# A change to a kernel

A Trainium2 kernel in raw Bass for eight cores. Each change is traced through the code before it is run; then its result is given, and at the end why.

## The inputs

From the reference program:

~~~python
D_MODEL = 1024
BATCH = 8
SEQ = 4096
DEPTH = 1
CHUNK = 64
N_LEFT_CHUNKS = 8
BAND = (N_LEFT_CHUNKS + 1) * CHUNK
D_MIX = D_MODEL
D_ATTN = D_MIX // 2
HEAD_DIM = 64
N_HEADS = D_ATTN // HEAD_DIM
D_POOL = D_MIX - D_ATTN
POOL_WINDOWS = (2, 4, 8, 16)
N_POOL_GROUPS = len(POOL_WINDOWS)
POOL_GROUP_DIM = D_POOL // N_POOL_GROUPS
REL_CLIP = 128
N_REL = 2 * REL_CLIP + 1
D_FF = 2816
D_IN = 3 * D_ATTN + D_POOL
EPS = 1e-6
NEG_INF = -1e30
def setup_inputs(seed: int = 0) -> dict:
    key = jax.random.key(seed)
    ks = jax.random.split(key, 20)
    f32 = jnp.float32
    L = DEPTH
    def nrm(k, shape, fan_in):
        return jax.random.normal(k, shape, f32) * fan_in ** -0.5
    def gain(k, shape):
        return 1.0 + 0.1 * jax.random.normal(k, shape, f32)
    return {
        "x": jax.random.normal(ks[0], (BATCH, SEQ, D_MODEL), f32),
        "ffn1_norm": gain(ks[1], (L, D_MODEL)),
        "ffn1_w_gate": nrm(ks[2], (L, D_MODEL, D_FF), D_MODEL),
        "ffn1_w_up": nrm(ks[3], (L, D_MODEL, D_FF), D_MODEL),
        "ffn1_w_down": nrm(ks[4], (L, D_FF, D_MODEL), D_FF),
        "mix_norm": gain(ks[5], (L, D_MODEL)),
        "w_in": nrm(ks[6], (L, D_MODEL, D_IN), D_MODEL),
        "q_norm": gain(ks[7], (L, HEAD_DIM)),
        "k_norm": gain(ks[8], (L, HEAD_DIM)),
        "rel_bias": 0.5 * jax.random.normal(ks[9], (L, N_HEADS, N_REL), f32),
        "pool_w": nrm(ks[10], (L, N_POOL_GROUPS, POOL_GROUP_DIM, POOL_GROUP_DIM), POOL_GROUP_DIM),
        "pool_scale": gain(ks[11], (L, D_POOL)),
        "w_out": nrm(ks[12], (L, D_MIX, D_MODEL), D_MIX),
        "ffn2_norm": gain(ks[13], (L, D_MODEL)),
        "ffn2_w_gate": nrm(ks[14], (L, D_MODEL, D_FF), D_MODEL),
        "ffn2_w_up": nrm(ks[15], (L, D_MODEL, D_FF), D_MODEL),
        "ffn2_w_down": nrm(ks[16], (L, D_FF, D_MODEL), D_FF),
        "final_norm": gain(ks[17], (L, D_MODEL)),
    }
~~~

## The kernel

This version passes the check below. Parts that the changes do not touch are left out, as marked.

~~~python
import numpy as np
from contextlib import ExitStack
import concourse.bass as bass
import concourse.mybir as mybir
from concourse.bass_utils import run_bass_kernel_spmd
F32 = mybir.dt.float32
BF16 = mybir.dt.bfloat16
ALU = mybir.AluOpType
AF = mybir.ActivationFunctionType
AX = mybir.AxisListType
D = 1024
DFF = 2816
NFC = DFF // 128
NDC = D // 128
T = 512
NR = 5
EPS = 1e-6
POOL_W = (2, 4, 8, 16)
G1, GM, G2, GF, QG, KG, PSC = 0, 8, 16, 24, 32, 33, 34
GCOL = {"N1": G1, "NM": GM, "N2": G2, "NF": GF}
MASKED = -30000.0
N_REL = 257
COLS = {"g1": 4096, "d1": 2816, "in": 4096, "out": 4096, "g2": 4096, "d2": 2816}
HELD = 6
def stages(NT):
    out = [dict(kind="NX", norm=("N1", 0))]
    out.append(dict(kind="GU", f=1, t=0, fin=[], sq=[(("N1", 1), 10)]))
    out.append(dict(kind="D", f=1, t=0, norm=("N1", 1)))
    out.append(dict(kind="GU", f=1, t=1, fin=[(("NM", 0), 2)], sq=[]))
    out.append(dict(kind="P", t=0, norm=None))
    out.append(dict(kind="DA", f=1, t=1, a=0, norm=None, hold=True))
    out.append(dict(kind="W", t=0))
    out.append(dict(kind="DT", f=1, t=1, norm=("N2", 0)))
    for i in range(1, NT):
        more = i + 1 < NT
        fin, sq = [(("NM", i), 2)], [(("N1", i + 1), 10)] if more else []
        if i == 1:
            fin, sq = [(("NM", 1), 9)], [(("NM", 1), 0), (("N1", 2), 13)]
        out.append(dict(kind="GU", f=2, t=i - 1, fin=fin, sq=sq))
        out.append(dict(kind="P", t=i, norm=("N1", i + 1) if more else None))
        out.append(dict(kind="DA", f=2, t=i - 1, a=i, norm=("N1", i + 1) if more else None, hold=not more))
        if more:
            out.append(dict(kind="GU", f=1, t=i + 1, fin=[(("NF", i - 1), 2)], sq=[]))
            out.append(dict(kind="W", t=i))
            out.append(dict(kind="D", f=1, t=i + 1, norm=("N2", i)))
        else:
            out.append(dict(kind="W", t=i))
            out.append(dict(kind="DT", f=2, t=i - 1, norm=("N2", i)))
            out.append(dict(kind="GU", f=2, t=i, fin=[(("NF", i - 1), 9)], sq=[(("NF", i - 1), 0)]))
            out.append(dict(kind="D", f=2, t=i, norm=None))
    out.append(dict(kind="NX", norm=("NF", NT - 1)))
    return out
def build_program(S):
    NT = S // T
    nc = bass.Bass("TRN2", target_bir_lowering=False, dynamic_dma_scratch_size=8192)
    dt = nc.dram_tensor
    x_h = dt("x", [NT, 128, NDC * T], F32, kind="ExternalInput").ap()
# ... lines 58 to 71 left out
    y_h = dt("y", [NT, 128, NDC * T], F32, kind="ExternalOutput").ap()
    plan = stages(NT)
    norm_no, h_slot, h_reader = {}, {}, {}
    gu_no, d_no = {}, {}
    units, first_unit = [], {}
    n_gu = n_d = 0
    for s_, st_ in enumerate(plan):
        k = st_["kind"]
        first_unit[s_] = len(units)
# ... lines 81 to 83 left out
            gu_no[s_] = n_gu
            n_gu += 1
            units += [("g%d" % st_["f"], u) for u in range(11)]
            for nm, _ in st_["sq"]:
                norm_no[nm] = len(norm_no)
            h_reader[("N1" if st_["f"] == 1 else "N2", st_["t"])] = ("GU", gu_no[s_])
        if k in ("D", "DA"):
            d_no[s_] = n_d
            n_d += 1
            held = k == "DA" and st_["hold"]
            units += [("d%d" % st_["f"], u) for u in range(HELD if held else 8)]
            if not held:
                norm_no[("NM" if st_["f"] == 1 else "NF", st_["t"])] = len(norm_no)
# ... lines 97 to 105 left out
    h_before, last = {}, {}
    for nm in sorted((n for n in norm_no if n[0] != "NF"), key=norm_no.get):
        h_slot[nm] = len(h_slot) % 2
        h_before[nm] = last.get(h_slot[nm])
        last[h_slot[nm]] = nm
    landed = {n: 16 * (n // NR + 1) for n in range(len(units))}
    whole = [st_["norm"] for st_ in plan if st_["kind"] in ("NX", "DT")]
    def whole_before(q):
        return sum(norm_no[nm] < q for nm in whole)
    def a_units(i):
        return 16 if i == 0 else 20
    def a_base(i):
        return 0 if i == 0 else 16 + 20 * (i - 1)
    def a_unit(i, n):
        per = a_units(i) // 4
        return n // per, (4, 0, 1, 2, 3)[n % per]
    def pair_end(i, n):
        return n % (a_units(i) // 4) == a_units(i) // 4 - 1
    def steps(i):
        per = a_units(i) // 4
        parts = [(0, 1), (2, 3)] if per == 4 else [(0, 1), (2, 3), (4,)]
        units_ = [tuple(per * hp + u for u in part) for hp in range(4) for part in parts]
        sizes = {0: (18, 11), NT - 1: (14, 8, 7)}.get(i, (20, 12, 8))
        out = [(7, units_[0], ())]
        for k, weigh in enumerate(units_):
            out.append((sizes[k % len(parts)], units_[k + 1] if k + 1 < len(units_) else (), weigh))
        out.append(((HELD if i in (0, NT - 1) else 8) * NFC - sum(o[0] for o in out), (), ()))
        return out
    def chunks_done(i, k):
        g = [o[0] for o in steps(i)]
        return range(sum(g[:k]) // NFC, sum(g[:k + 1]) // NFC)
    with ExitStack() as es:
        E = es.enter_context
        sb = lambda name, shape, dtype: E(nc.sbuf_tensor(name, shape, dtype))
        wr = sb("wr", [128, NR, 4096], BF16)
        xt = sb("xt", [128, 3, NDC, T], F32)
        hT = sb("hT", [128, 2, NDC, T], BF16)
        hid = sb("hid", [128, NFC, T], BF16)
        kT = sb("kT", [128, 4, 2 * T], BF16)
        V = sb("V", [128, 8, 4, 3, 64], BF16)
        qn = sb("qn", [128, 4, T], BF16)
        tab = sb("tab", [128, 8, 320], F32)
        PT = sb("PT", [128, 4, 2, T], BF16)
# ... lines 149 to 154 left out
        nsq = sb("nsq", [128, 2, T], F32)
        nacc = sb("nacc", [128, 2, T], F32)
        split = sb("split", [128, 3, T], BF16)
        onesb = sb("onesb", [128, 128], BF16)
        rstd = sb("rstd", [128, 2, T], F32)
        sq = sb("sq", [128, 2, T], BF16)
        rr = sb("rr", [128, 2, T], F32)
        prm = sb("prm_s", [128, 48], F32)
        epsc = sb("epsc", [128, 2], F32)
        onesf = sb("onesf", [128, 128], F32)
        bdiag = sb("bdiag", [128, 128], BF16)
        poolw = sb("poolw_s", [128, 4, 128], BF16)
        invc = sb("invc_s", [128, 4, 16], F32)
        gd = sb("gd", [128, 8], F32)
        ps = E(nc.psum_tensor("ps", [128, 4096], F32))
        rows = xt[:, 2].rearrange("p c t -> p (c t)")[:, 0:136 + 8 * N_REL]
        sem = lambda name: E(nc.semaphore(name))
        s_prm, s_c, s_c16 = sem("prm"), sem("const"), sem("const16")
        s_w0 = sem("w0_first")
        s_w = [sem(f"w{s}") for s in range(NR)]
        s_x0 = [sem(f"x0_{c}") for c in range(4)]
        s_x = [sem(f"x{b}") for b in range(3)]
        s_y = [sem(f"y{b}") for b in range(3)]
        p_gate, p_up, p_down = sem("p_gate"), sem("p_up"), sem("p_down")
# ... lines 179 to 182 left out
        a_nsq, a_nln, a_rstd = sem("a_nsq"), sem("a_nln"), sem("a_rstd")
        v_set, v_guard = sem("v_set"), sem("v_guard")
        g_set = sem("g_set")
        v_hid, v_res, v_mres = sem("v_hid"), sem("v_res"), sem("v_mres")
        v_add, v_h, v_split = sem("v_add"), sem("v_h"), sem("v_split")
        v_tree, v_dT, v_qk, v_bias, v_o = sem("v_tree"), sem("v_dT"), sem("v_qk"), sem("v_bias"), sem("v_o")
        block = E(nc.Block())
        bank = lambda b: ps[:, b * 512:(b + 1) * 512]
        SETUP = 5
        TREE = (2, 3, 4, 5)
        def wslot(n, cols):
            return wr[:, n % NR, 0:cols]
        def w_sem(n):
            return s_w[n % NR]
        def freed(n):
            s_ = max(s for s in first_unit if first_unit[s] <= n and plan[s]["kind"] not in ("NX",))
            st_, k = plan[s_], n - first_unit[s_]
            if st_["kind"] == "GU":
                return p_up, 22 * gu_no[s_] + 2 * k + 2
            if st_["kind"] in ("D", "DA"):
                return p_down, 8 * d_no[s_] + k + 1
            if st_["kind"] == "DT":
                return p_down, 8 * d_no[s_] + HELD + k + 1
            if st_["kind"] == "P":
                return ((p_u, 4 * st_["t"] + 4), (p_qk, 8 * st_["t"] + 4), (p_qk, 8 * st_["t"] + 8),
                        (p_v, 4 * st_["t"] + 4))[k]
            return p_out, 8 * st_["t"] + 4 * k + 4
        def h_done(nm):
            kind, k = h_reader[nm]
            return (p_up, 22 * k + 22) if kind == "GU" else (p_v, 4 * k + 4)
        def tensor_program(e):
            def token_sums(nm):
                q = norm_no[nm]
                if q >= 1:
                    e.wait_ge(a_nln, q)
                if nm in whole:
                    e.wait_ge(v_add, 7 * q + 7)
                    e.matmul(bank(7), lhsT=onesf[:], rhs=nacc[:, q % 2, :], start=True, stop=True).then_inc(p_sum, 1)
                else:
                    for k in range(3):
                        e.wait_ge(v_split, 5 * (q - whole_before(q)) + (1, 3, 5)[k])
                        ins = e.matmul(bank(7), lhsT=onesb[:], rhs=split[:, k, :], start=(k == 0), stop=(k == 2))
                    ins.then_inc(p_sum, 1)
            def gate_up(s_, st_):
                g, n0 = gu_no[s_], first_unit[s_]
                nm = ("N1" if st_["f"] == 1 else "N2", st_["t"])
                h, q = hT[:, h_slot[nm]], norm_no[nm]
                before = plan[s_ - 1]["kind"]
                if before not in ("NX", "DT"):
                    e.wait_ge(v_h, 8 * q + 8)
                prev_d = [d for s, d in d_no.items() if s < s_]
                prev_a = [p["a"] for p in plan[:s_] if p["kind"] == "DA"]
                j0 = 0
                if before == "NX":
                    w = wslot(n0, 4096).rearrange("p (m c f) -> p m c f", m=2, c=NDC)
                    e.wait_ge(s_w0, 16)
                    for c in range(NDC):
                        if c == NDC // 2:
                            e.wait_ge(w_sem(n0), landed[n0])
                        e.wait_ge(v_h, 8 * q + c + 1)
                        for j in range(2):
                            ins = e.matmul(bank(j), lhsT=w[:, 0, c, j * 128:j * 128 + 128], rhs=h[:, c, :], start=(c == 0),
                                           stop=(c == NDC - 1))
                            if c == NDC - 1:
                                ins.then_inc(p_gate, 1)
                            ins = e.matmul(bank(2 + j), lhsT=w[:, 1, c, j * 128:j * 128 + 128], rhs=h[:, c, :],
                                           start=(c == 0), stop=(c == NDC - 1))
                            if c == NDC - 1:
                                ins.then_inc(p_up, 1)
                    j0 = 2
                for j in range(j0, NFC):
                    n = n0 + j // 2
                    w = wslot(n, 4096).rearrange("p (m c f) -> p m c f", m=2, c=NDC)
                    lo = (j % 2) * 128
                    if j >= 2:
                        e.wait_ge(a_silu, 22 * g + j - 1)
                    elif prev_d:
                        e.wait_ge(v_res, 8 * max(prev_d) + 7 + j)
                    if j % 2 == 0:
                        e.wait_ge(w_sem(n), landed[n])
                    for c in range(NDC):
                        if j == 0 and before == "DT":
                            e.wait_ge(v_h, 8 * q + c + 1)
                        ins = e.matmul(bank(j % 2), lhsT=w[:, 0, c, lo:lo + 128], rhs=h[:, c, :], start=(c == 0),
                                       stop=(c == NDC - 1))
                    ins.then_inc(p_gate, 1)
                    if j >= 2:
                        e.wait_ge(v_hid, 22 * g + j - 1)
                    elif prev_a:
                        e.wait_ge(v_o, 8 * max(prev_a) + 7 + j)
                    for c in range(NDC):
                        ins = e.matmul(bank(2 + j % 2), lhsT=w[:, 1, c, lo:lo + 128], rhs=h[:, c, :], start=(c == 0),
                                       stop=(c == NDC - 1))
                    ins.then_inc(p_up, 1)
                    for fin, j1 in st_["fin"]:
                        if j == j1:
                            token_sums(fin)
            def down_mm(s_, m):
                dc, fc = divmod(m, NFC)
                n = first_unit[s_] + (dc - HELD if plan[s_]["kind"] == "DT" else dc)
                w = wslot(n, 2816).rearrange("p (c f) -> p c f", f=128)
                if fc == 0:
                    e.wait_ge(w_sem(n), landed[n])
                    if dc >= 2:
                        e.wait_ge(v_res, 8 * d_no[s_] + dc - 1)
                if dc == 0:
                    g = max(gu_no[s] for s in gu_no if s < s_)
                    if fc == 0:
                        e.wait_ge(a_silu, 22 * g + 22)
                    e.wait_ge(v_hid, 22 * g + fc + 1)
                ins = e.matmul(bank(dc % 2), lhsT=w[:, fc, :], rhs=hid[:, fc, :], start=(fc == 0), stop=(fc == NFC - 1))
                if fc == NFC - 1:
                    ins.then_inc(p_down, 1)
            def down(s_, st_):
                for m in range(8 * NFC):
                    down_mm(s_, m)
                    if m == NFC + 10 and st_["norm"] is not None:
                        token_sums(st_["norm"])
            def down_held(s_, st_):
                for m in range(HELD * NFC, 8 * NFC):
                    down_mm(s_, m)
                    if m == HELD * NFC + 14:
                        token_sums(st_["norm"])
            def projections(s_, st_):
                i, n0 = st_["t"], first_unit[s_]
# ... lines 308 to 311 left out
                h = hT[:, h_slot[nm]]
                e.wait_ge(v_h, 8 * norm_no[nm] + 8)
                g = max(gu_no[s] for s in gu_no if s < s_)
                for fu in range(4):
                    n = n0
                    w = wslot(n, 4096).rearrange("p (k c f) -> p k c f", k=4, c=NDC)
                    if fu == 0:
                        e.wait_ge(w_sem(n), landed[n])
                    if fu >= 2:
                        e.wait_ge(a_u, 4 * i + fu - 1)
# ... lines 322 to 331 left out
                def head_sums(r):
                    if r >= 2:
                        e.wait_ge(a_ln, 8 * i + r - 1)
                    elif r == 1 and st_["norm"] is not None:
                        e.wait_ge(a_nln, norm_no[st_["norm"]] + 1)
                    e.wait_ge(a_sq, 8 * i + r + 1)
                    e.matmul(bank(6 + r % 2), lhsT=bdiag[:], rhs=sq[:, r % 2, :], start=True, stop=True).then_inc(p_ones, 1)
# ... lines 339 to 367 left out
            def pooled(i, g):
                if g >= 2:
                    e.wait_ge(a_pool, 4 * i + g - 1)
                else:
                    e.wait_ge(a_ln, 8 * i + 7 + g)
                e.wait_ge(v_dT, 4 * i + g + 1)
                e.matmul(bank(6 + g % 2), lhsT=poolw[:, g, :], rhs=apT[:, 4 + g, :], start=True, stop=True).then_inc(p_pool, 1)
            def score_blocks(i, b):
                own, prev = i % 2, (i + 1) % 2
                if b == 4:
                    return [(own, 0, 0, 512)]
                if b == 3:
                    return [(prev, 3, 0, 512)]
                out = [(own, b + 1, (b + 1) * 128, 512)]
                return out if i == 0 else [(prev, b, 0, (b + 1) * 128)] + out
# ... lines 383 to 426 left out
            def out_projection(s_, st_):
                i, n0 = st_["t"], first_unit[s_]
                e.wait_ge(v_o, 8 * i + 6)
                e.wait_ge(a_pool, 4 * i + 4)
                def out_mm(dc, fc, first, last):
                    w = wslot(n0 + dc // 4, 4096).rearrange("p (k c f) -> p k c f", k=4, c=8)
                    ins = e.matmul(bank(4 + dc % 3), lhsT=w[:, dc % 4, fc, :], rhs=apT[:, fc, :], start=first, stop=last)
                    if last:
                        ins.then_inc(p_out, 1)
                e.wait_ge(w_sem(n0), landed[n0])
                for dc in range(2):
                    for fc in (4, 5, 6, 7, 0, 1, 2):
                        out_mm(dc, fc, fc == 4, False)
                e.wait_ge(v_o, 8 * i + 8)
                for dc in range(2):
                    out_mm(dc, 3, False, True)
                for dc in range(2, NDC):
                    if dc == 4:
                        e.wait_ge(w_sem(n0 + 1), landed[n0 + 1])
                    if dc >= 3:
                        e.wait_ge(v_mres, 8 * i + dc - 2)
                    for fc in range(8):
                        out_mm(dc, fc, fc == 0, fc == 7)
            e.wait_ge(v_set, 3)
            for s_, st_ in enumerate(plan):
                if st_["kind"] == "NX":
                    token_sums(st_["norm"])
                elif st_["kind"] == "GU":
                    gate_up(s_, st_)
                elif st_["kind"] == "D":
                    down(s_, st_)
                elif st_["kind"] == "DT":
                    down_held(s_, st_)
                elif st_["kind"] == "P":
                    projections(s_, st_)
                elif st_["kind"] == "DA":
                    down_attention(s_, st_)
                else:
                    out_projection(s_, st_)
        def scalar_program(e):
            def square(nm, c):
                q, t = norm_no[nm], nm[1]
                if c == 0:
                    if q >= 2:
                        e.wait_ge(p_sum, q - 1)
                    dst = nacc[:, q % 2, :]
                else:
                    m = 7 * q + c - 1
                    if m >= 2:
                        e.wait_ge(v_add, m - 1)
                    dst = nsq[:, m % 2, :]
                e.activation(out=dst, in_=xt[:, t % 3, c, :], func=AF.Square).then_inc(a_nsq, 1)
            def root(nm):
                q = norm_no[nm]
                e.wait_ge(p_sum, q + 1)
                if q >= 2:
                    e.wait_ge(v_h, 8 * (q - 1))
                e.activation(out=rstd[:, q % 2, :], in_=bank(7), func=AF.Ln, scale=1.0 / D,
                             bias=epsc[:, 0:1]).then_inc(a_nln, 1)
                e.wait_ge(a_nln, q + 1)
                e.activation(out=rstd[:, q % 2, :], in_=rstd[:, q % 2, :], func=AF.Exp, scale=-0.5).then_inc(a_rstd, 1)
            def gate_up(s_, st_):
                g = gu_no[s_]
                for j in range(NFC):
                    e.wait_ge(p_gate, 22 * g + j + 1)
                    if 22 * g + j >= 2:
                        e.wait_ge(v_hid, 22 * g + j - 1)
                    e.activation(out=sg[:, j % 2, :], in_=bank(j % 2), func=AF.Silu).then_inc(a_silu, 1)
                    for nm, j1 in st_["fin"]:
                        if j == j1 + 2:
                            root(nm)
                    for nm, j1 in st_["sq"]:
                        if j == j1 and nm[0] == "N1":
                            e.wait_ge(s_x[nm[1] % 3], 16 * (nm[1] // 3 + (nm[1] % 3 != 0)))
                        if j1 <= j < j1 + NDC:
                            square(nm, j - j1)
            def down_held(s_, st_):
                root(st_["norm"])
            def square_chunk(s_, st_, dc):
                e.wait_ge(v_res, 8 * d_no[s_] + dc + 1)
                square(("NM" if st_["f"] == 1 else "NF", st_["t"]), dc)
            def down(s_, st_):
                if st_["f"] == 2:
                    e.activation(out=epsc[:, 1:2], in_=epsc[:, 0:1], func=AF.Ln)
                for dc in range(NDC):
                    square_chunk(s_, st_, dc)
                    if dc == 0 and st_["norm"] is not None:
                        root(st_["norm"])
            def projections(s_, st_):
                i = st_["t"]
                for fu in range(4):
                    e.wait_ge(p_u, 4 * i + fu + 1)
                    if 4 * i + fu >= 2:
                        e.wait_ge(v_dT, 4 * i + fu - 1)
                    e.activation(out=ub[:, fu % 2, 16:16 + T], in_=bank(4 + fu % 2), func=AF.Copy).then_inc(a_u, 1)
                    if fu == 0 and st_["norm"] is not None:
                        root(st_["norm"])
                def head_root(r):
                    n = 8 * i + r
                    e.wait_ge(p_ones, n + 1)
                    if r >= 2:
                        e.wait_ge(v_qk, n - 1)
                    elif i > 0:
                        e.wait_ge(v_o, 8 * i)
                    e.activation(out=rr[:, r % 2, :], in_=bank(6 + r % 2), func=AF.Ln, scale=1.0 / 64,
                                 bias=epsc[:, 0:1]).then_inc(a_ln, 1)
                    e.wait_ge(a_ln, n + 1)
                    e.activation(out=rr[:, r % 2, :], in_=rr[:, r % 2, :], func=AF.Exp, scale=-0.5).then_inc(a_rr, 1)
                def values(ts):
                    e.wait_ge(p_v, 4 * i + ts + 1)
                    e.activation(out=V[:, 4 * (i % 2) + ts, :, 0:3:2, :],
                                 in_=bank(4 + ts % 2).rearrange("p (a e d) -> p a e d", a=4, e=2),
                                 func=AF.Copy).then_inc(a_v, 1)
                def pooled(g):
                    e.wait_ge(p_pool, 4 * i + g + 1)
                    e.activation(out=apT[:, 4 + g, :], in_=bank(6 + g % 2), func=AF.Copy,
                                 scale=prm[:, PSC + g:PSC + g + 1]).then_inc(a_pool, 1)
                for fq in range(8):
                    e.wait_ge(p_qk, 8 * i + fq + 1)
                    if 8 * i + fq >= 2:
                        e.wait_ge(p_ones, 8 * i + fq - 1)
                    e.activation(out=sq[:, fq % 2, :], in_=bank(fq % 4), func=AF.Square).then_inc(a_sq, 1)
                    if fq >= 1:
                        head_root(fq - 1)
                values(0)
                head_root(7)
                for ts in range(1, 4):
                    values(ts)
                    pooled(ts - 1)
                pooled(3)
            def exp_scores(i, n):
                hp, b = a_unit(i, n)
                k = a_base(i) + n
                e.wait_ge(v_bias, k + 1)
                if k >= 4:
                    e.wait_ge(p_pv, k - 3)
                lo = (b + 1) * 128 if i == 0 and b < 3 else 0
                pair = ps[:, (4 + 2 * (n % 2)) * 512:(6 + 2 * (n % 2)) * 512].rearrange("p (e t) -> p e t", e=2)
                e.activation(out=PT[:, n % 4, :, lo:T], in_=pair[:, :, lo:T], func=AF.Exp, scale=0.125,
                             bias=gd[:, 7:8]).then_inc(a_exp, 1)
# ... lines 567 to 587 left out
            def out_projection(s_, st_):
                i = st_["t"]
                for dc in range(NDC):
                    e.wait_ge(v_mres, 8 * i + dc + 1)
                    square(("N2", i), dc)
            e.wait_ge(v_set, 1)
            for s_, st_ in enumerate(plan):
                if st_["kind"] == "NX":
                    if s_ == 0:
                        for c in range(NDC):
                            if c % 2 == 0:
                                e.wait_ge(s_x0[c // 2], 16)
                            square(("N1", 0), c)
                    root(st_["norm"])
                elif st_["kind"] == "GU":
                    gate_up(s_, st_)
                elif st_["kind"] == "D":
                    down(s_, st_)
                elif st_["kind"] == "DT":
                    down_held(s_, st_)
                elif st_["kind"] == "P":
                    if st_["t"] == 0:
                        e.wait_ge(s_prm, 16)
                        e.wait_ge(v_guard, 9)
                    projections(s_, st_)
# ... lines 613 to 616 left out
        def vector_program(e):
            def add_square(nm, c):
                if c == 0:
                    return
                q = norm_no[nm]
                m = 7 * q + c - 1
                e.wait_ge(a_nsq, 8 * q + c + 1)
                if c >= 2:
                    e.wait_ge(v_add, m)
                e.tensor_tensor(out=nacc[:, q % 2, :], in0=nacc[:, q % 2, :], in1=nsq[:, m % 2, :],
                                op=ALU.add).then_inc(v_add, 1)
                if c == NDC - 1 and nm not in whole:
                    parts(q)
# ... lines 630 to 640 left out
            def normed(nm, c):
                q, t = norm_no[nm], nm[1]
                col = GCOL[nm[0]] + c
                if c == 0:
                    e.wait_ge(a_rstd, q + 1)
                    if nm[0] != "NF" and h_before[nm] is not None:
                        done, val = h_done(h_before[nm])
                        e.wait_ge(done, val)
                src = xt[:, t % 3, c, :]
                dst = src if nm[0] == "NF" else hT[:, h_slot[nm], c, :]
                e.scalar_tensor_tensor(out=dst, in0=src, scalar=prm[:, col:col + 1], in1=rstd[:, q % 2, :], op0=ALU.mult,
                                       op1=ALU.mult).then_inc(v_h, 1)
            def gate_up(s_, st_):
                g = gu_no[s_]
                prev_d = [d for s, d in d_no.items() if s < s_]
                for j in range(NFC):
                    e.wait_ge(p_up, 22 * g + j + 1)
                    e.wait_ge(a_silu, 22 * g + j + 1)
                    if j == 0 and prev_d:
                        e.wait_ge(p_down, 8 * max(prev_d) + 8)
                    e.tensor_tensor(out=hid[:, j, :], in0=sg[:, j % 2, :], in1=bank(2 + j % 2), op=ALU.mult).then_inc(v_hid, 1)
                    for nm, j1 in st_["fin"]:
                        if j1 + 3 <= j < j1 + 7:
                            normed(nm, 2 * (j - j1 - 3))
                            normed(nm, 2 * (j - j1 - 3) + 1)
                    for nm, j1 in st_["sq"]:
                        if j1 <= j < j1 + NDC:
                            add_square(nm, j - j1)
                    if s_ == 3 and j >= 18:
                        table_part(j - 18)
            def table_part(k):
# ... lines 672 to 690 left out
                else:
# ... lines 692 to 700 left out
                    e.tensor_scalar(out=gd[:, 6:7], in0=gd[:, 5:6], scalar1=-1.0, scalar2=60.0, op0=ALU.mult,
                                    op1=ALU.add).then_inc(v_guard, 1)
                    e.wait_ge(v_guard, 8)
                    e.tensor_scalar(out=gd[:, 7:8], in0=gd[:, 6:7], scalar1=0.0, scalar2=None,
                                    op0=ALU.min).then_inc(v_guard, 1)
            def down_held(s_, st_):
                for c in range(NDC):
                    normed(st_["norm"], c)
                    if c == 3:
                        residual(s_, st_, HELD)
                residual(s_, st_, HELD + 1)
            def residual(s_, st_, dc):
                e.wait_ge(p_down, 8 * d_no[s_] + dc + 1)
                xs = xt[:, st_["t"] % 3, dc, :]
                e.scalar_tensor_tensor(out=xs, in0=bank(dc % 2), scalar=0.5, in1=xs, op0=ALU.mult,
                                       op1=ALU.add).then_inc(v_res, 1)
            def down(s_, st_):
                nm = ("NM" if st_["f"] == 1 else "NF", st_["t"])
                for dc in range(NDC):
                    residual(s_, st_, dc)
                    if st_["norm"] is not None and 2 <= dc < 6:
                        normed(st_["norm"], 2 * (dc - 2))
                        normed(st_["norm"], 2 * (dc - 2) + 1)
                    add_square(nm, dc)
            def window_means(i, g):
                W_ = 16 + T
                A, B = ptmp[:, 0, :], ptmp[:, 1, :]
                U = ub[:, g % 2, :]
                t0 = sum(TREE[k] + 2 for k in range(g)) + 22 * i + (2 * g if i == 0 else 8)
                if t0 > 0:
                    e.wait_ge(v_tree, t0)
                e.tensor_copy(out=U[:, 0:16], in_=tails[:, g, :]).then_inc(v_tree, 1)
                e.wait_ge(a_u, 4 * i + g + 1)
                e.wait_ge(v_tree, t0 + 1)
                e.tensor_copy(out=tails[:, g, :], in_=U[:, T:T + 16]).then_inc(v_tree, 1)
                e.tensor_tensor(out=A[:, 1:W_], in0=U[:, 1:W_], in1=U[:, 0:W_ - 1], op=ALU.add).then_inc(v_tree, 1)
                Sx = A
                t0 += 3
                if g >= 1:
                    e.wait_ge(v_tree, t0)
                    e.tensor_tensor(out=B[:, 3:W_], in0=A[:, 3:W_], in1=A[:, 1:W_ - 2], op=ALU.add).then_inc(v_tree, 1)
                    Sx = B
                if g >= 2:
                    e.wait_ge(v_tree, t0 + 1)
                    e.tensor_tensor(out=A[:, 7:W_], in0=B[:, 7:W_], in1=B[:, 3:W_ - 4], op=ALU.add).then_inc(v_tree, 1)
                    Sx = A
                if g >= 3:
                    e.wait_ge(v_tree, t0 + 2)
                    e.tensor_tensor(out=B[:, 15:W_], in0=A[:, 15:W_], in1=A[:, 7:W_ - 8], op=ALU.add).then_inc(v_tree, 1)
                    Sx = B
                t0 += g
                e.wait_ge(v_tree, t0)
                dst = apT[:, 4 + g, :]
                if i == 0:
                    e.tensor_tensor(out=ptmp2[:], in0=Sx[:, 16:32], in1=invc[:, g, :], op=ALU.mult).then_inc(v_tree, 1)
                    e.wait_ge(v_tree, t0 + 1)
                    e.tensor_tensor(out=dst[:, 0:16], in0=ptmp2[:], in1=U[:, 16:32], op=ALU.subtract).then_inc(v_tree, 1)
                    t0 += 2
                lo = 16 if i == 0 else 0
                e.scalar_tensor_tensor(out=dst[:, lo:T], in0=Sx[:, 16 + lo:W_], scalar=1.0 / POOL_W[g],
                                       in1=U[:, 16 + lo:W_], op0=ALU.mult, op1=ALU.subtract).then_inc(v_tree, 1)
                e.wait_ge(v_tree, t0 + 1)
                e.engine_nop().then_inc(v_dT, 1)
            def projections(s_, st_):
                i = st_["t"]
                for g in range(3):
                    window_means(i, g)
                for fq in range(8):
                    if fq == 4:
                        window_means(i, 3)
                    e.wait_ge(a_rr, 8 * i + fq + 1)
                    pb = bank(fq % 4)
                    dst = qn[:, fq, :] if fq < 4 else kT[:, fq - 4, (i % 2) * T:(i % 2) * T + T]
                    gain = prm[:, QG:QG + 1] if fq < 4 else prm[:, KG:KG + 1]
                    e.scalar_tensor_tensor(out=dst, in0=pb, scalar=gain, in1=rr[:, fq % 2, :], op0=ALU.mult,
                                           op1=ALU.mult).then_inc(v_qk, 1)
# ... lines 777 to 792 left out
            def heads_scaled(i, hp):
                e.wait_ge(a_den, 4 * i + hp + 1)
                e.tensor_tensor(out=apT[0:64, hp, :], in0=bank(2)[0:64, :], in1=rr[0:64, hp % 2, :],
                                op=ALU.mult).then_inc(v_o, 1)
                e.tensor_tensor(out=apT[64:128, hp, :], in0=bank(3)[64:128, :], in1=rr[64:128, hp % 2, :],
                                op=ALU.mult).then_inc(v_o, 1)
# ... lines 799 to 818 left out
            def out_projection(s_, st_):
                i = st_["t"]
                for dc in range(NDC):
                    e.wait_ge(p_out, 8 * i + dc + 1)
                    xs = xt[:, i % 3, dc, :]
                    e.tensor_tensor(out=xs, in0=bank(4 + dc % 3), in1=xs, op=ALU.add).then_inc(v_mres, 1)
                    if dc > 0:
                        add_square(("N2", i), dc - 1)
                add_square(("N2", i), NDC - 1)
            e.memset(epsc[:], EPS).then_inc(v_set, 1)
            e.memset(onesf[:], 1.0).then_inc(v_set, 1)
            e.memset(onesb[:], 1.0).then_inc(v_set, 1)
            e.memset(tails[:], 0.0).then_inc(v_set, 1)
            e.memset(gd[:], 0.0).then_inc(v_set, 1)
            e.wait_ge(s_prm, 16)
            for s_, st_ in enumerate(plan):
                if st_["kind"] == "NX":
                    if s_ == 0:
                        for c in range(1, NDC):
                            add_square(("N1", 0), c)
                    for c in range(NDC):
                        normed(st_["norm"], c)
                elif st_["kind"] == "GU":
                    gate_up(s_, st_)
                elif st_["kind"] == "D":
                    down(s_, st_)
                elif st_["kind"] == "DT":
                    down_held(s_, st_)
                elif st_["kind"] == "P":
                    projections(s_, st_)
                elif st_["kind"] == "DA":
                    down_attention(s_, st_)
                else:
                    out_projection(s_, st_)
        def gpsimd_program(e):
            for half, x_part, landing in ((0, 1, s_w0), (1, 3, s_w[0])):
                e.wait_ge(s_x0[x_part], 16)
                c0 = half * NDC // 2
                e.dma_start(out=wslot(0, 4096).rearrange("p (m c f) -> p m c f", m=2, c=NDC)[:, :, c0:c0 + NDC // 2],
                            in_=w_h["g1"][0].rearrange("p (m c f) -> p m c f", m=2, c=NDC)[:, :, c0:c0 + NDC // 2]
                            ).then_inc(landing, 16)
            for n, (kind, k) in enumerate(units):
                if n == 0:
                    continue
                if n >= NR:
                    done, val = freed(n - NR)
                    e.wait_ge(done, val)
                e.dma_start(out=wslot(n, COLS[kind]), in_=w_h[kind][k]).then_inc(s_w[n % NR], 16)
                if n == NR:
                    e.memset(V[:, :, :, 1, :], 1.0).then_inc(g_set, 1)
                    e.dma_start(out=bdiag[:], in_=cb_h[:, :]).then_inc(s_c16, 16)
                    e.dma_start(out=poolw[:].rearrange("p g d -> p (g d)"), in_=poolw_h[:, :]).then_inc(s_c16, 16)
        def sync_program(e):
            def load_x(t):
                if t >= 3:
                    e.wait_ge(s_y[t % 3], 16 * (t // 3))
                e.dma_start(out=xt[:, t % 3], in_=x_h[t].rearrange("p (c t) -> p c t", c=NDC)).then_inc(s_x[t % 3], 16)
            def store_y(t):
                e.wait_ge(v_h, 8 * norm_no[("NF", t)] + 8)
                e.dma_start(out=y_h[t].rearrange("p (c t) -> p c t", c=NDC), in_=xt[:, t % 3]).then_inc(s_y[t % 3], 16)
            e.dma_start(out=prm[:], in_=prm_h[:, :]).then_inc(s_prm, 16)
            for c in range(4):
                e.dma_start(out=xt[:, 0, 2 * c:2 * c + 2, :],
                            in_=x_h[0].rearrange("p (c t) -> p c t", c=NDC)[:, 2 * c:2 * c + 2, :]).then_inc(s_x0[c], 16)
            e.wait_ge(p_up, 2)
            load_x(1)
            for s_, st_ in enumerate(plan):
                if st_["kind"] == "GU" and st_["f"] == 1 and st_["t"] == 1:
                    e.wait_ge(p_up, 24)
                    e.dma_start(out=rows, in_=rows_h[:, :]).then_inc(s_c, 16)
                    e.dma_start(out=tab[:].rearrange("p h q -> p (h q)"), in_=bias_h[:, :]).then_inc(s_c, 16)
                    e.dma_start(out=invc[:].rearrange("p g t -> p (g t)"), in_=invc_h[:, :]).then_inc(s_c, 16)
                if st_["kind"] == "GU" and st_["f"] == 2 and st_["t"] == 0:
                    e.wait_ge(v_guard, 4)
                    e.wait_ge(p_out, 1)
                    load_x(2)
                if st_["kind"] == "W" and 0 < st_["t"] < NT - 1:
                    store_y(st_["t"] - 1)
                if st_["kind"] == "D" and st_["f"] == 1 and 2 <= st_["t"] < NT - 1:
                    e.wait_ge(p_down, 8 * d_no[s_] + 1)
                    load_x(st_["t"] + 1)
                if st_["kind"] == "D" and st_["t"] == NT - 1 and st_["f"] == 2:
                    store_y(NT - 2)
            t = NT - 1
            for c in range(0, NDC, 2):
                e.wait_ge(v_h, 8 * norm_no[("NF", t)] + c + 2)
                e.dma_start(out=y_h[t].rearrange("p (c t) -> p c t", c=NDC)[:, c:c + 2, :],
                            in_=xt[:, t % 3, c:c + 2, :]).then_inc(s_y[t % 3], 16)
            for b in range(3):
                e.wait_ge(s_y[b], 16 * ((NT - b + 2) // 3 + (3 if b == (NT - 1) % 3 else 0)))
        @block.sync
        def _(e):
            sync_program(e)
        @block.gpsimd
        def _(e):
            gpsimd_program(e)
        @block.scalar
        def _(e):
            scalar_program(e)
        @block.vector
        def _(e):
            vector_program(e)
        @block.tensor
        def _(e):
            tensor_program(e)
    return nc
def host_consts(q_norm, k_norm, rel_bias, pool_w, pool_scale, ffn1_norm, mix_norm, ffn2_norm, final_norm):
    f32 = np.float32
    prm = np.zeros((128, 48), f32)
    for col, g in ((G1, ffn1_norm), (GM, mix_norm), (G2, ffn2_norm), (GF, final_norm)):
        prm[:, col:col + 8] = np.asarray(g, f32).reshape(8, 128).T
    prm[:, QG] = np.tile(np.asarray(q_norm, f32), 2)
    prm[:, KG] = np.tile(np.asarray(k_norm, f32), 2)
# ... lines 932 to 950 left out
    return dict(prm=prm, cb=cb, invc=invc.reshape(128, 64), biasT=biasT, rows=rows, poolw=pw)
def gate_up_units(wg, wu):
    w = np.stack([np.asarray(wg, np.float32), np.asarray(wu, np.float32)])
    w = w.reshape(2, 8, 128, 11, 256).transpose(3, 2, 0, 1, 4)
    return np.ascontiguousarray(w).reshape(11, 128, 4096)
def down_units(wd):
    w = np.asarray(wd, np.float32).reshape(22, 128, 8, 128).transpose(2, 1, 0, 3)
    return np.ascontiguousarray(w).reshape(8, 128, 2816)
def in_units(w):
    w = np.asarray(w, np.float32)
    out = []
    for lo in (1536, 0, 512):
        out.append(w[:, lo:lo + 512].reshape(8, 128, 4, 128).transpose(1, 2, 0, 3).reshape(128, 4096))
    out.append(w[:, 1024:1536].reshape(8, 128, 512).transpose(1, 0, 2).reshape(128, 4096))
    return np.ascontiguousarray(np.stack(out))
def out_units(w):
    w = np.asarray(w, np.float32).reshape(8, 128, 2, 4, 128).transpose(2, 1, 3, 0, 4)
    return np.ascontiguousarray(w).reshape(2, 128, 4096)
_NC_CACHE = {}
def make_in_maps(inputs, S):
# ... lines 971 to 979 left out
    NT = S // T
# ... lines 981 to 983 left out
        maps.append(dict(x=np.ascontiguousarray(xb).reshape(NT, 128, 4096), **shared))
    return maps
def kernel(**inputs):
    inputs = {k: np.asarray(v) for k, v in inputs.items()}
    B, S, _ = inputs["x"].shape
    if S not in _NC_CACHE:
# ... lines 990 to 999 left out
~~~

## The check

Each version is built for the chip and then run in the instruction-level simulator with its race detector on. The run must end, and the outputs must be finite and agree with the reference within bounds. A version can fail by a data race, a semaphore race, a deadlock, NaN or inf, wrong values, a read of memory that it has not written, or a refusal by the build. The simulator fills memory that was never written with NaN and refuses most reads of bytes that still belong to an earlier tile.

## Change 1, to the kernel above

~~~diff
--- before.py
+++ after.py
@@ -24,7 +24,7 @@
 HELD = 6
 def stages(NT):
     out = [dict(kind="NX", norm=("N1", 0))]
-    out.append(dict(kind="GU", f=1, t=0, fin=[], sq=[(("N1", 1), 10)]))
+    out.append(dict(kind="GU", f=1, t=0, fin=[], sq=[(("N1", 1), 14)]))
     out.append(dict(kind="D", f=1, t=0, norm=("N1", 1)))
     out.append(dict(kind="GU", f=1, t=1, fin=[(("NM", 0), 2)], sq=[]))
     out.append(dict(kind="P", t=0, norm=None))
@@ -47,8 +47,7 @@
             out.append(dict(kind="W", t=i))
             out.append(dict(kind="DT", f=2, t=i - 1, norm=("N2", i)))
             out.append(dict(kind="GU", f=2, t=i, fin=[(("NF", i - 1), 9)], sq=[(("NF", i - 1), 0)]))
-            out.append(dict(kind="D", f=2, t=i, norm=None))
-    out.append(dict(kind="NX", norm=("NF", NT - 1)))
+            out.append(dict(kind="DL", f=2, t=i, norm=("NF", i)))
     return out
 def build_program(S):
     NT = S // T
@@ -87,7 +86,7 @@
             for nm, _ in st_["sq"]:
                 norm_no[nm] = len(norm_no)
             h_reader[("N1" if st_["f"] == 1 else "N2", st_["t"])] = ("GU", gu_no[s_])
-        if k in ("D", "DA"):
+        if k in ("D", "DA", "DL"):
             d_no[s_] = n_d
             n_d += 1
             held = k == "DA" and st_["hold"]
@@ -109,7 +108,7 @@
         h_before[nm] = last.get(h_slot[nm])
         last[h_slot[nm]] = nm
     landed = {n: 16 * (n // NR + 1) for n in range(len(units))}
-    whole = [st_["norm"] for st_ in plan if st_["kind"] in ("NX", "DT")]
+    whole = [st_["norm"] for st_ in plan if st_["kind"] in ("NX", "DT", "DL")]
     def whole_before(q):
         return sum(norm_no[nm] < q for nm in whole)
     def a_units(i):
@@ -162,6 +161,7 @@
         prm = sb("prm_s", [128, 48], F32)
         epsc = sb("epsc", [128, 2], F32)
         onesf = sb("onesf", [128, 128], F32)
+        warm = sb("warm", [128, T], BF16)
         bdiag = sb("bdiag", [128, 128], BF16)
         poolw = sb("poolw_s", [128, 4, 128], BF16)
         invc = sb("invc_s", [128, 4, 16], F32)
@@ -186,9 +186,12 @@
         v_hid, v_res, v_mres = sem("v_hid"), sem("v_res"), sem("v_mres")
         v_add, v_h, v_split = sem("v_add"), sem("v_h"), sem("v_split")
         v_tree, v_dT, v_qk, v_bias, v_o = sem("v_tree"), sem("v_dT"), sem("v_qk"), sem("v_bias"), sem("v_o")
+        p_tail, p_tsum, a_tsq, a_tln, a_trs = sem("p_tail"), sem("p_tsum"), sem("a_tsq"), sem("a_tln"), sem("a_trs")
+        v_tres, v_tadd, v_ty = sem("v_tres"), sem("v_tadd"), sem("v_ty")
         block = E(nc.Block())
         bank = lambda b: ps[:, b * 512:(b + 1) * 512]
-        SETUP = 5
+        SETUP = 6
+        HALF = (slice(0, T // 2), slice(T // 2, T))
         TREE = (2, 3, 4, 5)
         def wslot(n, cols):
             return wr[:, n % NR, 0:cols]
@@ -199,7 +202,7 @@
             st_, k = plan[s_], n - first_unit[s_]
             if st_["kind"] == "GU":
                 return p_up, 22 * gu_no[s_] + 2 * k + 2
-            if st_["kind"] in ("D", "DA"):
+            if st_["kind"] in ("D", "DA", "DL"):
                 return p_down, 8 * d_no[s_] + k + 1
             if st_["kind"] == "DT":
                 return p_down, 8 * d_no[s_] + HELD + k + 1
@@ -211,6 +214,9 @@
             kind, k = h_reader[nm]
             return (p_up, 22 * k + 22) if kind == "GU" else (p_v, 4 * k + 4)
         def tensor_program(e):
+            def warm_up(n):
+                for _ in range(n):
+                    e.matmul(bank(0), lhsT=onesb[:], rhs=warm[:], start=True, stop=True)
             def token_sums(nm):
                 q = norm_no[nm]
                 if q >= 1:
@@ -298,6 +304,27 @@
                     down_mm(s_, m)
                     if m == NFC + 10 and st_["norm"] is not None:
                         token_sums(st_["norm"])
+            def down_last(s_, st_):
+                q, d = norm_no[st_["norm"]], d_no[s_]
+                for m in range(7 * NFC):
+                    down_mm(s_, m)
+                n = first_unit[s_] + 7
+                w = wslot(n, 2816).rearrange("p (c f) -> p c f", f=128)
+                def half_sums(h):
+                    e.wait_ge(v_tadd, h + 1)
+                    e.wait_ge(a_nln, q)
+                    e.matmul(bank(7 - h)[:, HALF[h]], lhsT=onesf[:], rhs=nacc[:, q % 2, HALF[h]], start=True,
+                             stop=True).then_inc(p_tsum, 1)
+                e.wait_ge(w_sem(n), landed[n])
+                e.wait_ge(v_res, 8 * d + 6)
+                for h in range(2):
+                    for fc in range(NFC):
+                        ins = e.matmul(bank(1 + 2 * h)[:, HALF[h]], lhsT=w[:, fc, :], rhs=hid[:, fc, HALF[h]], start=(fc == 0),
+                                       stop=(fc == NFC - 1))
+                        if h == 1 and fc == NFC - 4:
+                            half_sums(0)
+                    ins.then_inc(p_tail, 1)
+                half_sums(1)
             def down_held(s_, st_):
                 for m in range(HELD * NFC, 8 * NFC):
                     down_mm(s_, m)
@@ -447,14 +474,19 @@
                         e.wait_ge(v_mres, 8 * i + dc - 2)
                     for fc in range(8):
                         out_mm(dc, fc, fc == 0, fc == 7)
-            e.wait_ge(v_set, 3)
+            e.wait_ge(v_set, 4)
+            e.wait_ge(s_x0[0], 16)
+            warm_up(26)
             for s_, st_ in enumerate(plan):
                 if st_["kind"] == "NX":
                     token_sums(st_["norm"])
+                    warm_up(10)
                 elif st_["kind"] == "GU":
                     gate_up(s_, st_)
                 elif st_["kind"] == "D":
                     down(s_, st_)
+                elif st_["kind"] == "DL":
+                    down_last(s_, st_)
                 elif st_["kind"] == "DT":
                     down_held(s_, st_)
                 elif st_["kind"] == "P":
@@ -506,12 +538,28 @@
                 e.wait_ge(v_res, 8 * d_no[s_] + dc + 1)
                 square(("NM" if st_["f"] == 1 else "NF", st_["t"]), dc)
             def down(s_, st_):
-                if st_["f"] == 2:
-                    e.activation(out=epsc[:, 1:2], in_=epsc[:, 0:1], func=AF.Ln)
                 for dc in range(NDC):
                     square_chunk(s_, st_, dc)
                     if dc == 0 and st_["norm"] is not None:
                         root(st_["norm"])
+            def down_last(s_, st_):
+                q, t = norm_no[st_["norm"]], st_["t"]
+                e.activation(out=epsc[:, 1:2], in_=epsc[:, 0:1], func=AF.Ln)
+                for dc in range(7):
+                    square_chunk(s_, st_, dc)
+                m = 7 * q + 6
+                e.wait_ge(v_add, m - 1)
+                for h in range(2):
+                    e.wait_ge(v_tres, h + 1)
+                    e.activation(out=nsq[:, m % 2, HALF[h]], in_=xt[:, t % 3, 7, HALF[h]], func=AF.Square).then_inc(a_tsq, 1)
+                e.wait_ge(v_h, 8 * (q - 1))
+                for h in range(2):
+                    e.wait_ge(p_tsum, h + 1)
+                    rs = rstd[:, q % 2, HALF[h]]
+                    e.activation(out=rs, in_=bank(7 - h)[:, HALF[h]], func=AF.Ln, scale=1.0 / D,
+                                 bias=epsc[:, 0:1]).then_inc(a_tln, 1)
+                    e.wait_ge(a_tln, h + 1)
+                    e.activation(out=rs, in_=rs, func=AF.Exp, scale=-0.5).then_inc(a_trs, 1)
             def projections(s_, st_):
                 i = st_["t"]
                 for fu in range(4):
@@ -599,10 +647,13 @@
                                 e.wait_ge(s_x0[c // 2], 16)
                             square(("N1", 0), c)
                     root(st_["norm"])
+                    e.activation(out=epsc[:, 1:2], in_=epsc[:, 0:1], func=AF.Silu)
                 elif st_["kind"] == "GU":
                     gate_up(s_, st_)
                 elif st_["kind"] == "D":
                     down(s_, st_)
+                elif st_["kind"] == "DL":
+                    down_last(s_, st_)
                 elif st_["kind"] == "DT":
                     down_held(s_, st_)
                 elif st_["kind"] == "P":
@@ -722,6 +773,28 @@
                         normed(st_["norm"], 2 * (dc - 2))
                         normed(st_["norm"], 2 * (dc - 2) + 1)
                     add_square(nm, dc)
+            def down_last(s_, st_):
+                nm, t = st_["norm"], st_["t"]
+                q = norm_no[nm]
+                for dc in range(7):
+                    residual(s_, st_, dc)
+                    add_square(nm, dc)
+                m = 7 * q + 6
+                for h in range(2):
+                    e.wait_ge(p_tail, h + 1)
+                    xs = xt[:, t % 3, 7, HALF[h]]
+                    e.scalar_tensor_tensor(out=xs, in0=bank(1 + 2 * h)[:, HALF[h]], scalar=0.5, in1=xs, op0=ALU.mult,
+                                           op1=ALU.add).then_inc(v_tres, 1)
+                    e.wait_ge(a_tsq, h + 1)
+                    e.wait_ge(v_add, m)
+                    e.tensor_tensor(out=nacc[:, q % 2, HALF[h]], in0=nacc[:, q % 2, HALF[h]], in1=nsq[:, m % 2, HALF[h]],
+                                    op=ALU.add).then_inc(v_tadd, 1)
+                for h in range(2):
+                    e.wait_ge(a_trs, h + 1)
+                    for c in range(NDC):
+                        xs = xt[:, t % 3, c, HALF[h]]
+                        e.scalar_tensor_tensor(out=xs, in0=xs, scalar=prm[:, GF + c:GF + c + 1], in1=rstd[:, q % 2, HALF[h]],
+                                               op0=ALU.mult, op1=ALU.mult).then_inc(v_ty, 1)
             def window_means(i, g):
                 W_ = 16 + T
                 A, B = ptmp[:, 0, :], ptmp[:, 1, :]
@@ -828,6 +901,7 @@
             e.memset(epsc[:], EPS).then_inc(v_set, 1)
             e.memset(onesf[:], 1.0).then_inc(v_set, 1)
             e.memset(onesb[:], 1.0).then_inc(v_set, 1)
+            e.memset(warm[:], 1.0).then_inc(v_set, 1)
             e.memset(tails[:], 0.0).then_inc(v_set, 1)
             e.memset(gd[:], 0.0).then_inc(v_set, 1)
             e.wait_ge(s_prm, 16)
@@ -842,6 +916,8 @@
                     gate_up(s_, st_)
                 elif st_["kind"] == "D":
                     down(s_, st_)
+                elif st_["kind"] == "DL":
+                    down_last(s_, st_)
                 elif st_["kind"] == "DT":
                     down_held(s_, st_)
                 elif st_["kind"] == "P":
@@ -851,7 +927,7 @@
                 else:
                     out_projection(s_, st_)
         def gpsimd_program(e):
-            for half, x_part, landing in ((0, 1, s_w0), (1, 3, s_w[0])):
+            for half, x_part, landing in ((0, 0, s_w0), (1, 1, s_w[0])):
                 e.wait_ge(s_x0[x_part], 16)
                 c0 = half * NDC // 2
                 e.dma_start(out=wslot(0, 4096).rearrange("p (m c f) -> p m c f", m=2, c=NDC)[:, :, c0:c0 + NDC // 2],
@@ -880,7 +956,7 @@
             for c in range(4):
                 e.dma_start(out=xt[:, 0, 2 * c:2 * c + 2, :],
                             in_=x_h[0].rearrange("p (c t) -> p c t", c=NDC)[:, 2 * c:2 * c + 2, :]).then_inc(s_x0[c], 16)
-            e.wait_ge(p_up, 2)
+            e.wait_ge(p_up, 8)
             load_x(1)
             for s_, st_ in enumerate(plan):
                 if st_["kind"] == "GU" and st_["f"] == 1 and st_["t"] == 1:
@@ -897,15 +973,16 @@
                 if st_["kind"] == "D" and st_["f"] == 1 and 2 <= st_["t"] < NT - 1:
                     e.wait_ge(p_down, 8 * d_no[s_] + 1)
                     load_x(st_["t"] + 1)
-                if st_["kind"] == "D" and st_["t"] == NT - 1 and st_["f"] == 2:
+                if st_["kind"] == "DL":
                     store_y(NT - 2)
             t = NT - 1
-            for c in range(0, NDC, 2):
-                e.wait_ge(v_h, 8 * norm_no[("NF", t)] + c + 2)
-                e.dma_start(out=y_h[t].rearrange("p (c t) -> p c t", c=NDC)[:, c:c + 2, :],
-                            in_=xt[:, t % 3, c:c + 2, :]).then_inc(s_y[t % 3], 16)
+            for h in range(2):
+                for c in range(0, NDC, 2):
+                    e.wait_ge(v_ty, 8 * h + c + 2)
+                    e.dma_start(out=y_h[t].rearrange("p (c t) -> p c t", c=NDC)[:, c:c + 2, HALF[h]],
+                                in_=xt[:, t % 3, c:c + 2, HALF[h]]).then_inc(s_y[t % 3], 16)
             for b in range(3):
-                e.wait_ge(s_y[b], 16 * ((NT - b + 2) // 3 + (3 if b == (NT - 1) % 3 else 0)))
+                e.wait_ge(s_y[b], 16 * ((NT - b + 2) // 3 + (7 if b == (NT - 1) % 3 else 0)))
         @block.sync
         def _(e):
             sync_program(e)
~~~

### Trace

1. Hunks in order.
 - `stages`: the N1,1 squares move from j1=10 to 14. The closing D and NX become one `DL` with norm ("NF", i).
 - Numbering: `DL` joins the `d_no` branch, `whole` and `freed`.
 - Buffers: `warm` [128, 512] BF16, eight semaphores, SETUP 5→6, `HALF` slices of 256 columns.
 - Tensor: `warm_up` on bank 0; `down_last` on banks 0, 1, 3, 7, 6; start waits `v_set` 4 and `s_x0[0]`.
 - Scalar: the Ln preload moves to `down_last`; new squares and roots by halves; a Silu preload after the first root.
 - Vector: `down_last`, and a fourth memset, `warm`.
 - Gpsimd: unit 0's halves wait on `s_x0` 0 and 1, not 1 and 3.
 - Sync: `load_x(1)` waits `p_up` 8; the store of the last tile uses eight DMAs on `v_ty`; the final count is +7.

2. N1,1 at 14. The vector loop calls `add_square` for j = 14..21 (c = 0..7), and NFC is 22, so c = 7 falls on the last trip and `parts(q)` is called there. The body of `parts` is left out. The consumer is `token_sums` in the next D at m = 32; `parts` is called on the vector queue before any residual of D, so no cycle forms. Scalar waits `s_x[1]` ≥ 16 at j = 14. `load_x(1)` waits `p_up` 8, which the tensor reaches at j = 7. No gate_up work before j = 14 needs x tile 1, so this ends well.

3. Numbering. DL is not held, so `norm_no[("NF", NT-1)]` is set at the same place as for the old D, and eight d units are added. Call its numbers q and d; q is the largest. `whole` contains the same norm as the old NX gave, so `whole_before` is unchanged. `freed` covers unit k of DL with `p_down` 8d+k+1; with NR = 5, only k = 0..2 are ever needed, and DL raises `p_down` seven times.

4. Setup. Memsets run epsc, onesf, onesb, warm, tails, gd. The tensor waits `v_set` 4, so `onesb` and `warm` are written before `warm_up`. Six memsets match SETUP = 6; its uses are in left-out lines. Scalar waits `v_set` 1, which covers epsc before Silu reads column 0; column 1 is a throwaway that only scalar writes later.

5. Do the warm-up matmuls damage bank 0? They have start and stop set, BF16 operands, 512 columns: one bank. Nothing reads bank 0 until `p_gate`, which is raised after c = 7 of the real group, whose c = 0 has start=True. The Trainium skill's TensorE page states that matmuls start and complete in program order, so the leftovers precede the group. The root concurrently reads bank 7, another bank. `s_x0[0]` comes from sync's unconditional load. Closed.

6. Space. The shown tensors through PT total 172032 bytes per partition. The six left-out declarations, apT, sg, ub, ptmp, ptmp2 and tails by use, are at most about 21056 if the uncertain ones are F32. nsq, nacc, split, onesb, rstd, sq, rr add 21760; prm, epsc, onesf, bdiag, poolw, invc, gd add 2280. That is 217128, plus 1024 for warm: 218152. The active 224 KiB less the 8192-byte scratch argument is 221184. The addition fits, with the left-out sizes as an estimate.

7. DL on the tensor engine. dc = 0..6 run as in D on banks 0 and 1. For the last chunk, `wait_ge(v_res, 8d+6)` means residual 5 has read bank 1; residual 6 may still read bank 0, untouched. h = 0 writes bank 1, columns 0–255. h = 1 writes bank 3, columns 256–511; its former reader was hid j = 21, and dc = 0, fc = 21 waited `v_hid` 22g+22. Vector reads bank 1 meanwhile: different bank. `ins` after the loop is fc = 21 of each half, so `p_tail` goes 1, 2.

8. Can `half_sums(0)`, placed inside h = 1 at fc = 18, block its own producer? It needs `v_tadd` 1. Vector h = 0 needs `p_tail` 1 (already issued), then `a_tsq` 1. Scalar's first half needs `v_add` ≥ m-1 and `v_tres` 1. None needs h = 1. With m = 7q+6: earlier norms give 7q adds, and `add_square` for dc = 0..6 gives six (c = 0 returns), so `v_add` reaches exactly m. Vector's `wait_ge(v_add, m)` passes. The open bank 3 group is unaffected, since the sums go to bank 7.

9. Bank 7 and bank 6. `wait_ge(a_nln, q)` means roots 0..q-1 have read bank 7. Bank 6 gets `half_sums(1)`: its last user is out_projection dc = 5, read by vector at `v_mres` 8i+6. Vector then does the N2,i norm, and the last gate_up waits that norm's `v_h`, so the read precedes. Scalar reads bank 7 while bank 6 is written: no shared bank. The sum of half 0 reads nacc columns 0–255, and vector's later add goes into 256–511: disjoint bytes.

10. Second half. Vector takes `p_tail` 2, gives `v_tres` 2; scalar squares, `a_tsq` 2; vector gives `v_tadd` 2; tensor gives `p_tsum` 2. Scalar's first root comes after both squares, and none of those wait for a root. nsq slot m%2 was last read by add m-2, covered by `v_add` ≥ m-1. rstd slot q%2 was read by norm q-2, covered by `v_h` ≥ 8(q-1). Exp waits `a_tln` h+1.

11. Final scaling in place. Vector waits `a_trs` h+1. Scalar had waited `v_res` 8d+7 and `v_tres` 2 before the first Ln, so all chunks are written and all squares are read; ScalarE is strict FIFO by the skill's TensorE page. The multiply uses GF+c gains and the matching half of rstd, as `normed` did. chunk 7's factor 0.5 is kept.

12. Stores. `v_ty` ends at 16; waits run 2, 4, 6, 8, 10, 12, 14, 16. Each DMA sends only scaled columns. For NT = 8, t = 7, slot 1: (8-1+2)//3 = 3, +7 = 10; earlier stores of tiles 1 and 4 give 2, plus eight gives 10. No partial wait is made on these eight, so sharing the semaphore is harmless. `store_y(NT-2)` at DL waits 8·norm_no+8 = 8q, reached in the last gate_up. No one waits for `v_h` beyond 8q now.

13. Gpsimd's earlier waits only pace the loads: `s_w0` and `s_w[0]` are still raised once each for unit 0, and landed[0] = 16. `wslot(0)` has no earlier user.

14. Weighing: no fault was met. The riskiest access is `half_sums(1)` into bank 6 beside the old out-projection reads, closed by the gate_up's `v_h` wait; next is the sum of half 0 inside the open group, closed by `v_tadd` depending only on h = 0. Remaining doubt lies in left-out lines such as SETUP's uses. The forecast is a pass.

Verdict before the run: it passes the check (chance of passing: 88 in 100).

### Result

The version passed the check.

## Why change 1 passed

A near version failed with a data race:

~~~text
PsumBankConflict: PSUM bank conflict (core 0): DVE READ(ps) and the earlier PE WRITE(ps) both use PSUM bank 1, partitions 0-31, and nothing orders them: the earlier instruction is PE instruction #11182 and engine DVE is only synchronized with PE instructions through #11163.
Prior Instruction I-21470 :  PE Matmult out=[dt.float32@ps_set+768:[[4096, 128], [1, 256]]] in=[dt.bfloat16@hid_set+9472:[[11264, 128], [1, 256]], dt.bfloat16@wr_set+6400:[[20480, 128], [1, 128]]] start_tensor_calc=False stop_tensor_calc=False tile_size=(128, 128) tile_position=(0, 0) 
[cut]
~~~

From that version to this one:

~~~diff
--- before.py
+++ after.py
@@ -314,5 +314,5 @@
                     e.wait_ge(v_tadd, h + 1)
                     e.wait_ge(a_nln, q)
-                    e.matmul(bank(7)[:, HALF[h]], lhsT=onesf[:], rhs=nacc[:, q % 2, HALF[h]], start=True,
+                    e.matmul(bank(7 - h)[:, HALF[h]], lhsT=onesf[:], rhs=nacc[:, q % 2, HALF[h]], start=True,
                              stop=True).then_inc(p_tsum, 1)
                 e.wait_ge(w_sem(n), landed[n])
@@ -320,5 +320,5 @@
                 for h in range(2):
                     for fc in range(NFC):
-                        ins = e.matmul(bank(1)[:, HALF[h]], lhsT=w[:, fc, :], rhs=hid[:, fc, HALF[h]], start=(fc == 0),
+                        ins = e.matmul(bank(1 + 2 * h)[:, HALF[h]], lhsT=w[:, fc, :], rhs=hid[:, fc, HALF[h]], start=(fc == 0),
                                        stop=(fc == NFC - 1))
                         if h == 1 and fc == NFC - 4:
@@ -557,5 +557,5 @@
                     e.wait_ge(p_tsum, h + 1)
                     rs = rstd[:, q % 2, HALF[h]]
-                    e.activation(out=rs, in_=bank(7)[:, HALF[h]], func=AF.Ln, scale=1.0 / D,
+                    e.activation(out=rs, in_=bank(7 - h)[:, HALF[h]], func=AF.Ln, scale=1.0 / D,
                                  bias=epsc[:, 0:1]).then_inc(a_tln, 1)
                     e.wait_ge(a_tln, h + 1)
@@ -784,5 +784,5 @@
                     e.wait_ge(p_tail, h + 1)
                     xs = xt[:, t % 3, 7, HALF[h]]
-                    e.scalar_tensor_tensor(out=xs, in0=bank(1)[:, HALF[h]], scalar=0.5, in1=xs, op0=ALU.mult,
+                    e.scalar_tensor_tensor(out=xs, in0=bank(1 + 2 * h)[:, HALF[h]], scalar=0.5, in1=xs, op0=ALU.mult,
                                            op1=ALU.add).then_inc(v_tres, 1)
                     e.wait_ge(a_tsq, h + 1)
~~~

The easiest place to break is the second half of the last chunk: vector is released to read half 0 while the tensor engine already writes half 1. The line that holds it is `bank(1 + 2 * h)[:, HALF[h]]`, in both the matmul and the vector read: half 0 uses bank 1, half 1 bank 3.

The near version used `bank(1)` for both. Its message names the PE write at `ps_set+768`, which is 512 + 256: bank 1, columns 256–511, half 1. The hid offset 9472 = 18·512 + 256 gives fc = 18. DVE was synchronized through #11163; #11182 is 19 later, and fc = 18 is the nineteenth matmul of that half, so #11163 is likely half 0's last matmul, the one that raises `p_tail` to 1. The DVE read is half 0's `scalar_tensor_tensor`: half 1's read waits for `p_tail` 2, after every matmul of half 1, and residual 5's read of bank 1 comes before both halves through `wait_ge(v_res, 8 * d + 6)`. Disjoint columns did not help.

The rule is in the message and the Trainium skill's PSUM page: two engines on one bank and quadrant must be ordered. That page reports error 1004 and wrong data on a chip.

`bank(7 - h)` does the same for the sums: half 1's sum waits for `v_tadd` 2, not for scalar's Ln of half 0. That pair in one bank was not run to a message. Bank 3's earlier reader is closed by `wait_ge(v_hid, 22 * g + fc + 1)` at fc = 21.

The trace in hindsight. The forecast was right. Step 7 decided it: "Vector reads bank 1 meanwhile: different bank" is what the near version lacked. Step 9 did the same for banks 7 and 6. The last step ranked the old readers of bank 6 as riskiest, yet the near failure was on bank 1, which step 7 had closed. Step 6 rested on an estimate of left-out declarations, and step 2 on the unseen body of `parts`; step 4 left SETUP's uses open. The pass settles for the checker that the build fits and that these lines hold.

To carry over. When a last matmul is split into column halves so that another engine can read one half while the next is written, check that the halves lie in different PSUM banks, for the write and the read alike; disjoint columns of one bank and quadrant still conflict.
